# A change to a kernel

A Trainium2 kernel in raw Bass. Each change is traced through the code before it is run; then its result is given, and at the end why.

## The inputs

From the reference program:

~~~python
D_MODEL = 1024
BATCH = 1
SEQ = 256
DEPTH = 2
DEC_BATCH = 8
DEC_SEQ = 1
PAST_LEN = 2048
PAGE_SIZE = 128
TOK_WIDTH = 3 * D_MODEL // 4
MEM_WIDTH = D_MODEL // 4
MIX_WIDTH = TOK_WIDTH + MEM_WIDTH
MEM_HEADS = 4
MEM_HEAD_DIM = MEM_WIDTH // MEM_HEADS
N_MEM = 256
RWKV_HEAD_DIM = 64
RWKV_HEADS = TOK_WIDTH // RWKV_HEAD_DIM
RWKV_DECAY_RANK = 64
RWKV_A_RANK = 64
RWKV_GATE_RANK = 128
RWKV_GN_EPS = 64e-5
GLA_HEADS = 4
GLA_K_WIDTH = TOK_WIDTH // 2
GLA_DK = GLA_K_WIDTH // GLA_HEADS
GLA_DV = TOK_WIDTH // GLA_HEADS
GLA_GATE_RANK = 16
GLA_TAU = 16.0
GLA_CHUNK = 64
IN_COLS = 3 * TOK_WIDTH + MEM_WIDTH
N_GROUPS = 4
EXPERTS_PER_GROUP = 8
N_EXPERTS = N_GROUPS * EXPERTS_PER_GROUP
TOP_K_IN_GROUP = 2
EXPERT_FF = D_MODEL // 2
MOE_BLOCK = 128
N_RWKV_LAYERS = (DEPTH + 1) // 2
N_GLA_LAYERS = DEPTH // 2
NORM_EPS = 1e-6
kernel_name = 'hybrid_rwkv7_gla_memxattn_hmoe_step'
~~~

The reference program's inputs, by name, type and shape:

~~~text
x_prompt: float32 [1, 256, 1024]
x_sample: float32 [8, 1, 1024]
mem_prompt: float32 [1, 256, 1024]
state_rwkv_S: float32 [1, 8, 12, 64, 64]
state_rwkv_shift: float32 [1, 8, 1024]
state_gla_S: float32 [1, 8, 4, 96, 192]
cache_mem_k: float32 [2, 8, 256, 4, 64]
cache_mem_v: float32 [2, 8, 256, 4, 64]
norm_mix_g: float32 [2, 1024]
norm_ffn_g: float32 [2, 1024]
norm_mem_g: float32 [2, 1024]
norm_final_g: float32 [1024]
w_in: float32 [2, 1024, 2560]
w_out: float32 [2, 1024, 1024]
w_mem_kv: float32 [2, 1024, 512]
rw_mu: float32 [1, 6, 1024]
rw_w0: float32 [1, 768]
rw_w1: float32 [1, 1024, 64]
rw_w2: float32 [1, 64, 768]
rw_a0: float32 [1, 768]
rw_a1: float32 [1, 1024, 64]
rw_a2: float32 [1, 64, 768]
rw_g1: float32 [1, 1024, 128]
rw_g2: float32 [1, 128, 768]
rw_k_k: float32 [1, 768]
rw_k_a: float32 [1, 768]
rw_r_k: float32 [1, 12, 64]
rw_ln_g: float32 [1, 768]
rw_ln_b: float32 [1, 768]
gla_a1: float32 [1, 1024, 16]
gla_a2: float32 [1, 16, 384]
gla_ab: float32 [1, 384]
gla_norm_g: float32 [1, 192]
router_wg: float32 [2, 1024, 4]
router_bg: float32 [2, 4]
router_we: float32 [2, 1024, 32]
router_be: float32 [2, 32]
exp_w_up: float32 [2, 32, 1024, 1024]
exp_w_down: float32 [2, 32, 512, 1024]
~~~

## The kernel

This version passes the check below. Parts that the changes do not touch are left out, as marked.

~~~python
from contextlib import ExitStack
import numpy as np
import concourse.bass as bass
from concourse import mybir
ALU = mybir.AluOpType
ACT = mybir.ActivationFunctionType
F32 = mybir.dt.float32
I32 = mybir.dt.int32
U32 = mybir.dt.uint32
AXX = mybir.AxisListType.X
D = 1024
KT = D // 128
TP = 256
# ... lines 14 to 18 left out
C = 64
NCH = TP // C
PAIRS = TOK // 128
TILES = [(0, 128), (128, 128), (256, TS)]
# ... lines 23 to 26 left out
NE = 32
# ... lines 28 to 49 left out
def tiles_through(g):
    l = int(g >= CHUNKS[0])
    return FREE[l][g - CHUNKS[0] * l] + FREE[0][-1] * l
# ... lines 53 to 71 stand in the diff
def c_at(c, name, half):
    mine = [r for r in ORDER if ROUNDS[r[1]] == ROUNDS[name]]
    return 2 * mine.index((c, name)) + half + 1
C_TOTAL = 2 * NCH * sum(e == "dve" for e in ROUNDS.values())
C_ACT = 2 * NCH * sum(e == "act" for e in ROUNDS.values())
# ... lines 77 to 79 left out
def rest_at(it, name):
    steps = next(v for v in REST.values() if name in v)
    return len(steps) * it + steps.index(name)
# ... lines 83 to 88 left out
rw1 r_pe1 r_act1 r_dve1 ryw1
stored out_stored
vec_in vecT_ps vecT masks lora_in chunk_in0 chunk_in1 chunk_in2 pj_ps pj_out shift_stored
# ... lines 92 to 98 stand in the diff
        s = {n: ctx.enter_context(nc.semaphore(n)) for n in SEMS}
        def sb(name, cols, dt=F32, rows=128):
            return ctx.enter_context(nc.sbuf_tensor(name, [rows, cols], dt))
# ... lines 102 to 114 left out
        ident = sb("ident", 128)
        before = sb("before", 128)
# ... lines 117 to 122 left out
        vecT = sb("vecT", 90)
        dm = sb("dm", 7 * C)[:, :].rearrange("p (m n) -> p m n", m=7)
        upto = sb("upto", 128)
        block64 = sb("block64", 128)
# ... lines 127 to 131 left out
        arena = over["arena"]
        pos = [0]
        def carve(n):
            a = arena[:, pos[0]:pos[0] + n]
# ... lines 136 to 142 stand in the diff
        br = carve(36)
        lg = carve(3 * 36).rearrange("p (t n) -> p t n", t=3)
        g8 = carve(3 * 8).rearrange("p (t n) -> p t n", t=3)
# ... lines 146 to 181 left out
        ps = [ctx.enter_context(nc.psum_tensor(f"bank{i}", [128, 512], F32)) for i in range(8)]
# ... lines 183 to 207 left out
        b_ = Area(slot[1])
# ... lines 209 to 211 left out
        PT = b_.take(4 * 2 * TP).rearrange("p (h m t) -> p h m t", h=4, m=2)
# ... lines 213 to 219 left out
        b_ = Area(slot[1])
        Q += [k3(b_.take(PAIRS * T), PAIRS) for _ in range(3)]
        t_at = b_.at
        TT = [k3(b_.take(KT * T), KT) for _ in range(3)]
# ... lines 224 to 228 left out
        b_ = Area(slot[1], t_at)
        c_ = Area(arena, lora_at)
        t_ = Area(hT.rearrange("p k t -> p (k t)"))
# ... lines 232 to 240 stand in the diff
        SC = k3(hT.rearrange("p k t -> p (k t)")[:, 0:PAIRS * T], PAIRS)
        E2 = k3(hT.rearrange("p k t -> p (k t)")[:, 0:PAIRS * T], PAIRS)
        E1, E0 = (k3(h.rearrange("p t d -> p (t d)")[:, PAIRS * TP * n:PAIRS * TP * (n + 1)], PAIRS) for n in range(2))
        lam = sb("lam", PAIRS * NCH)[:, :].rearrange("p (q c) -> p q c", c=NCH)
# ... lines 245 to 259 left out
        h_ = Area(h.rearrange("p t d -> p (t d)"))
# ... lines 261 to 263 left out
        b_ = Area(slot[1])
# ... lines 265 to 289 left out
            def link(ins):
                n[0] += 1
                ins.then_inc(sem, 1)
                eng.wait_ge(sem, n[0])
            return link
        def load_up(sp, e, sl, l, sems):
            for u, sem in enumerate(sems):
# ... lines 297 to 308 left out
        def _(sp):
# ... lines 310 to 328 left out
            for l in range(DEPTH):
# ... lines 330 to 374 left out
                else:
                    sp.wait_ge(s["g_ps"], 10)
# ... lines 377 to 381 left out
                if l == 0:
                    for u in range(2):
                        sp.dma_start(state(O["sample_rwkv_S"])[u], wch[2][sample_rows[u], :]).then_inc(s["dec_out"], 16)
                if l == 0:
                    sp.wait_ge(s["t_dve"], T_MIXED)
                else:
                    sp.wait_ge(s["mixed"], 3)
# ... lines 389 to 394 left out
                sp.wait_ge(s["dec_out"], 32)
# ... lines 396 to 445 left out
        def _(pool):
            link = chain(pool, s["pool_chain"])
            link(pool.memset(ident[:, :], 0.0))
# ... lines 449 to 455 stand in the diff
            pool.iota(iota_rank[:, :], pattern=[[1, CAP + RROWS]], base=1, channel_multiplier=0, allow_small_or_imprecise_dtypes=True)
            pool.iota(iota_e[:, :], pattern=[[1, NE]], base=0, channel_multiplier=0, allow_small_or_imprecise_dtypes=True)
            pool.iota(iota_g[:, :], pattern=[[1, GROUPS], [0, NE // GROUPS]], base=0, channel_multiplier=0, allow_small_or_imprecise_dtypes=True)
            pool.memset(cst[:, 0:1], EPS)
            link(pool.memset(valid[:, :], 1.0))
            link(pool.affine_select(out=valid[:, 2:3], in_=valid[:, 2:3], compare_op=ALU.is_gt, fill=0.0, base=TS,
                                    pattern=[[0, 1]], channel_multiplier=-1))
            link(pool.memset(upto[:, :], 1.0))
# ... lines 464 to 471 stand in the diff
                return last
            link(select(0))
# ... lines 474 to 490 left out
            def mixer0():
# ... lines 492 to 495 left out
                pool.dma_start(shn[0:TS, :], A["state_rwkv_shift"][0]).then_inc(s["shift_in"], 16)
# ... lines 497 to 501 left out
                pool.wait_ge(s["shiftT_ps"], 1)
                pool.memset(cZ[0], 0.0).then_inc(s["c_zero"], 1)
# ... lines 504 to 513 stand in the diff
                        last = pool.tensor_tensor(out[:, i, :], a(i), b(i), op)
                    return last
                S, P_ = (lambda i: DS[:, i, :]), (lambda i: Dt[:, i, :])
                pool.wait_ge(s["t_dve"], 5)
                for c in range(NCH):
                    pool.tensor_tensor(lamI[c], m6(6), lam[:, :, c:c + 1].broadcast_to([128, PAIRS, C]), ALU.mult)
                for n, v in enumerate((vr, vk, vv, vkk, vb, E2)):
                    if n == 2:
# ... lines 522 to 542 stand in the diff
                pool.wait_ge(s["t_act"], T_STATE_OUT + 1)
                for u in range(2):
                    pool.dma_start(O["prompt_rwkv_S"][0, 0].rearrange("(q u) i j -> u i q j", u=2)[u], cZout[64 * u:64 * u + 64, :, :]).then_inc(s["out_stored"], 16)
                pool.memset(h[:, 2, :], 0.0).then_inc(s["h_zero"], 1)
            def mixer1():
                pool.wait_ge(s["sat_out"], 2)
                pool.dma_start(gS[0:96, :, :, :].rearrange("p b h e -> p (b h) e"), A["state_gla_S"][0].rearrange("b h d e -> d (b h) e")).then_inc(s["gla_in"], 16)
                for c in range(NCH):
                    pool.memset(gkn[c], 0.0)
                    pool.memset(gqz[c], 0.0)
                pool.memset(gqm, 0.0).then_inc(s["gla_zero"], 1)
                pool.wait_ge(s["g_dve"], 6)
# ... lines 555 to 557 left out
                pool.wait_ge(s["t_dve"], 14)
                rms(slice(0, 4))
                pool.wait_ge(s["t_dve"], 15)
                rms(slice(8, 9))
                pool.wait_ge(s["t_dve"], 16)
# ... lines 563 to 569 left out
            def write_rows(dst, row, n, s_nat, s_wr):
                pool.wait_ge(s_nat, n + 1)
                for strip in range(STRIPS):
                    pool.dma_start(dst[bass.ds(row, CAP), strip * DW:(strip + 1) * DW], ynat[strip * CAP:(strip + 1) * CAP, :]).then_inc(s_wr, 16)
            def gather_rows(src, index, k, s_done, buf):
                for t, (_, n) in enumerate(TILES):
                    pool.indirect_dma_start(buf[0:n, t, :], None, src, bass.IndirectOffsetOnAxis(ap=index[0:n, 2 * t + k:2 * t + k + 1], axis=0)).then_inc(s_done, 16)
            for l in range(DEPTH):
# ... lines 578 to 590 left out
                    pool.wait_ge(s[f"rcomb{l}"], 2)
                with pool.Else():
                    pool.nop()
# ... lines 594 to 603 stand in the diff
                pos = ORDER_T.index(t)
                c, m = TILES[t]
                pe.wait_ge(s["norm_h"], 3 * (n - 1) + pos + 1)
                for u, b in enumerate(H_BANKS[t]):
                    per = KT // len(H_BANKS[t])
                    for k in range(per):
                        last = pe.transpose(ps[b][:, m * k:m * (k + 1)], h[0:m, t, (per * u + k) * 128:(per * u + k + 1) * 128], ident[0:m, 0:m])
# ... lines 611 to 641 left out
            def keys_T(l):
                kvn = att[l][3]
                for hp in range(2):
                    for m in range(2):
                        last = pe.transpose(ps[2][:, 256 * hp + 128 * m:256 * hp + 128 * (m + 1)], kvn[:, m, 128 * hp:128 * (hp + 1)], ident[:, :])
                last.then_inc(s["kT_ps"], 1)
            def small_T():
                pe.wait_ge(s["consts"], 1)
# ... lines 650 to 656 stand in the diff
                memT = att[0][2]
                pe.wait_ge(s["mm_T"], KT)
# ... lines 659 to 683 left out
            def gates1():
                base = tn[0]
# ... lines 686 to 695 left out
            def attention(l):
# ... lines 697 to 705 left out
                if l == 0:
                    pe.wait_ge(s["vecT"], 1)
# ... lines 708 to 716 left out
                if l == 0:
                    other = memory1()
                    next(other)
                    pe.wait_ge(s["shift_in"], 16)
# ... lines 721 to 723 left out
                    last.then_inc(s["shiftT_ps"], 1)
# ... lines 725 to 739 left out
                if l == 1:
                    other = gates1()
                    pe.wait_ge(s["vec_in"], 16 * 9)
                    pe.transpose(ps[3][0:96, 504:508], vraw1[0:4, 0:96], ident[0:4, 0:4]).then_inc(s["vecT_ps"], 1)
# ... lines 744 to 747 left out
                pe.wait_ge(s["vecT"], l + 1)
# ... lines 749 to 781 left out
            def output(l, then=lambda: None, steps=range(KT - 2)):
                buf = list(begun)
                begun.clear()
                def logits(t):
                    c, m = TILES[t]
                    pe.wait_ge(s["hT"], HT[3] * (2 * l + 1) + HT[ORDER_T.index(t) + 1])
# ... lines 788 to 818 left out
            def head_sums(src, n):
                for q in range(PAIRS):
                    last = pe.matmul(ps[2 + q][:, 0:T], block64[:, :], src[:, q, :], start=True, stop=True)
                last.then_inc(s["sum_ps"], 1)
            def mixer0():
                def columns(xi, chunks, behind=lambda q: None):
                    pe.wait_ge(s["xj"], xi + 1)
                    q = 0
                    for w in chunks:
                        if (xi, w) == (5, 256):
                            pe.wait_ge(s["t_dve"], 4)
# ... lines 830 to 836 left out
                for xi, (w, m) in enumerate(((lw1, 64), (la1, 64), (lg1, 128))):
                    pe.wait_ge(s["xj"], xi + 1)
                    product(lambda k: w[:, k, :], m, lambda k: blended(xi)[:, k, :])
                base = tn[0]
                def decay_and_rate(q):
                    if q == 0:
                        pe.wait_ge(s["pj_out"], base - 1)
                    product(lambda k: lw2[0:64, 128 * q:128 * (q + 1)], 128, lambda k: w1o[0:64, :], kt=1)
                    product(lambda k: la2[0:64, 128 * q:128 * (q + 1)], 128, lambda k: a1o[0:64, :], kt=1)
                def gate(q):
                    if q == 0:
                        pe.wait_ge(s["lora_s"], 1)
                    product(lambda k: lg2[:, 128 * q:128 * (q + 1)], 128, lambda k: g1o, kt=1)
                    if q == 1:
                        pe.wait_ge(s["t_dve"], 1)
# ... lines 852 to 870 left out
                HEADS = [(half ^ u, q, u) for half in (1, 0) for q in range(3) for u in range(2)]
                def group(c, name, *terms):
                    n = ORDER.index((c, name))
                    for o in NEEDS.get(name, ()):
# ... lines 875 to 881 stand in the diff
                        for i, term in enumerate(terms):
                            for hf, q, u in two:
                                lt, rh = heads(term, u, 3 * hf + q)
                                last[hf] = pe.matmul(ps[2 * (n % 4) + hf][64 * u:64 * u + 64, C * q:C * (q + 1)], lt, rh,
                                                     start=(i == 0), stop=(i == len(terms) - 1))
                    for hf in range(2):
                        last[hf].then_inc(s["c_ps"], 1)
                I6 = dm[:, 6, :].unsqueeze(1).broadcast_to([128, PAIRS, C])
                pe.wait_ge(s["pj_out"], tn[0])
                pe.wait_ge(s["t_dve"], 5)
# ... lines 892 to 899 stand in the diff
                        sample_out()
                    if (c, name) == (0, "Bn"):
                        sample_vectors()
                    if (c, name) == (0, "Kn"):
# ... lines 904 to 911 stand in the diff
                        else:
# ... lines 913 to 923 stand in the diff
                head_sums(vL, 3)
                for hf, q, u in HEADS:
                    lt, rh = heads((cZ[NCH % 2], I6), u, 3 * hf + q)
                    last = pe.matmul(ps[hf][64 * u:64 * u + 64, C * q:C * (q + 1)], lt, rh, start=True, stop=True)
                last.then_inc(s["qn_ps"], 1)
                pe.wait_ge(s["t_act"], T_STATE_OUT + 1)
                first_steps(0)
                pe.wait_ge(s["t_dve"], 8)
# ... lines 932 to 936 left out
                pe.wait_ge(s["t_dve"], T_MIXED)
            def mixer1():
# ... lines 939 to 953 left out
                def outer(n):
                    if n > 0:
                        pe.wait_ge(s["g_dve"], 2 + n)
# ... lines 957 to 959 left out
                    last.then_inc(s["g_ps"], 1)
                base = tn[0] - 9
# ... lines 962 to 964 left out
                pe.wait_ge(s["pj_out"], base + 13)
                for i, rows in enumerate(SQ):
                    last = pe.matmul(ps[6][rows, 0:96], gk[0:96, i, TP:T], ident[0:96, 0:96], start=True, stop=True)
                last.then_inc(s["g_ps"], 1)
                rows_of(0, bufs[0])
                pe.wait_ge(s["pj_out"], base + 14)
                pe.wait_ge(s["g_dve"], 1)
# ... lines 972 to 976 left out
                pe.wait_ge(s["t_dve"], 13)
                pe.wait_ge(s["g_dve"], 6)
                for t in range(2):
                    for i in range(4):
                        last = pe.transpose(ps[2 + t][:, 96 * i:96 * (i + 1)], gkh[0:96, i, 128 * t:128 * (t + 1)], ident[0:96, 0:96])
                    last.then_inc(s["g_ps"], 1)
                for t in range(2):
# ... lines 984 to 986 left out
                    last.then_inc(s["g_ps"], 1)
# ... lines 988 to 990 left out
                last.then_inc(s["g_ps"], 1)
# ... lines 992 to 1002 left out
                def state(c):
# ... lines 1004 to 1006 left out
                    last.then_inc(s["g_ps"], 1)
                pe.wait_ge(s["pj_out"], base + 18)
                pe.wait_ge(s["g_act"], 3)
                pe.wait_ge(s["g_dve"], 8)
# ... lines 1011 to 1013 left out
                pe.wait_ge(s["g_dve"], 9)
                across(1, True).then_inc(s["g_ps"], 1)
# ... lines 1016 to 1018 left out
                pe.wait_ge(s["g_dve"], 10)
# ... lines 1020 to 1022 left out
                pe.wait_ge(s["g_dve"], 11)
                across(3, True).then_inc(s["g_ps"], 1)
                state(3)
                rows_of(1, bufs[1])
            def mixed_T(t):
                for k in range(6):
                    last = pe.transpose(ps[4 + k // 3][:, 128 * (k % 3):128 * (k % 3 + 1)], nat[t].rearrange("p i e -> p (i e)")[:, 128 * k:128 * (k + 1)], ident[:, :])
                last.then_inc(s["g_ps"], 1)
            def mixed_T_sample():
# ... lines 1032 to 1038 left out
                last.then_inc(s["g_ps"], 1)
            def finish1():
                pe.wait_ge(s["g_dve"], 12)
                pe.wait_ge(s["g_act"], 5)
                mixed_T(0)
                pe.wait_ge(s["g_dve"], 13)
# ... lines 1045 to 1048 left out
                pe.wait_ge(s["mixed"], 2)
                def rest():
                    pe.wait_ge(s["g_dve"], 15)
                    mixed_T(1)
                    pe.wait_ge(s["mixed"], 3)
# ... lines 1054 to 1083 left out
            pe.transpose(ps[6][:, 0:DEPTH * KT], vrawg[0:DEPTH * KT, :], ident[0:DEPTH * KT, 0:DEPTH * KT]).then_inc(s["memg_ps"], 1)
            memory_T()
            for l in range(DEPTH):
# ... lines 1087 to 1099 left out
                rank(ps[3][:, NE:2 * NE], 2, [(0, ones), (2, before)]).then_inc(s["rank_ps"], 1)
                pe.wait_ge(s["gates"], 3 * l + 3)
                rank(ps[2][:, 0:NE], 1, [(0, ones), (2, ones), (1, before)]).then_inc(s["rank_ps"], 1)
                base = NE * l
                pe.wait_ge(s["m_G"], base + 1)
                gather(s["m_xg_ps"])
                rank(ps[4][:, 0:NE], 1, [(0, ones), (2, ones), (1, ones)]).then_inc(s["rank_ps"], 1)
                pe.wait_ge(s["m_xn"], base + 1)
# ... lines 1108 to 1122 left out
                def sum_between(g):
                    def step(k):
                        n = k - 3
                        if n == 0:
                            pe.wait_ge(s["m_S4T"], quads + g + 1)
                            pe.wait_ge(s["m_nat"], base + 4 * g + 4)
# ... lines 1129 to 1150 left out
                def expert(e, sl, par, loaded, prev, between=lambda k: None, final=False):
                    pe.wait_ge(s["m_xs"], base + e + 1)
                    for k in range(KT):
# ... lines 1154 to 1160 left out
                        if k == 3 and not final:
                            pe.wait_ge(s["m_G"], base + e + 2)
                            gather(s["m_xg_ps"])
                        if k == 4 and not final:
                            pe.wait_ge(s["m_xn"], base + e + 2)
# ... lines 1166 to 1168 left out
                def quad(g, final=False):
                    at = [loads[1] + 32 * g, loads[0] + 32 * g + 16, loads[1] + 32 * g + 16, loads[0] + 32 * g + 32]
                    prev = (0, 1, loads[0] + 32 * g)
                    for j in range(4):
                        sl = 1 - j % 2
                        between = (sum_between(g - 1), lambda k: None, places_between(g), lambda k: None)[j]
# ... lines 1175 to 1219 left out
        def _(act):
            link = chain(act, s["act_chain"])
            def norm_scale(n, t):
                _, m = TILES[t]
# ... lines 1224 to 1231 left out
            def copy_hT(n, t):
                c, m = TILES[t]
                for u, b in enumerate(H_BANKS[t]):
                    per = KT // len(H_BANKS[t])
                    act.wait_ge(s["hT_ps"], HT[3] * (n - 1) + HT[ORDER_T.index(t)] + u + 1)
# ... lines 1237 to 1248 left out
            def out(dst, m, n=T, func=ACT.Copy, **kw):
                act.wait_ge(s["pj_ps"], tn[0] + 1)
                act.activation(dst, ps[tn[0] % 2][0:m, 0:n], func, **kw).then_inc(s["pj_out"], 1)
                tn[0] += 1
            def attention(l):
# ... lines 1254 to 1286 left out
                for hd in range(4):
                    act.wait_ge(s["pT_ps"], 4 * l + hd + 1)
                    act.copy(PT[:, hd].rearrange("p m t -> p (m t)"), ps[4 + hd][:, :]).then_inc(s["pT"], 1)
# ... lines 1290 to 1310 left out
                else:
                    act.wait_ge(s["vecT"], 2)
# ... lines 1313 to 1321 left out
            def mixer0():
                act.wait_ge(s["sat_out"], 1)
                act.wait_ge(s["vecT"], 1)
# ... lines 1325 to 1329 left out
                act.activation(g1o, g1o, ACT.Identity, scale=0.5, bias=cst[:, 6:7]).then_inc(s["lora_s"], 1)
# ... lines 1331 to 1339 left out
                act.wait_ge(s["t_dve"], 2)
                act.wait_ge(s["shift_stored"], 32)
                act.activation(E1, SC[:, :, 0:TP], ACT.Exp, scale=-DECAY).then_inc(s["t_act"], 1)
                r_and_gate(3)
                act.activation(E0, SC[:, :, 0:TP], ACT.Exp, scale=DECAY).then_inc(s["t_act"], 1)
                act.wait_ge(s["t_act"], 2)
                act.activation(E2[:, :, TP:T], vld[:, :, TP:T], ACT.Exp, scale=-DECAY, bias=cst[:, 7:8])
                act.activation(E2[:, :, 0:TP], vld[:, :, 0:TP], ACT.Exp, scale=-DECAY, bias=cst[:, 5:6]).then_inc(s["t_act"], 1)
                for q in range(4, PAIRS):
                    r_and_gate(q)
                act.wait_ge(s["t_dve"], 3)
                link(act.activation(vL, vL, ACT.Ln, scale=2.0 ** 32))
                act.activation(vL, vL, ACT.Exp, scale=-0.5, bias=cst[:, 3:4]).then_inc(s["t_act"], 1)
                for q in range(PAIRS):
                    out(vv[:, q, :], 128)
                act.wait_ge(s["qn_ps"], 2)
# ... lines 1356 to 1363 stand in the diff
                    to = vL[:, :, C * c:C * (c + 1)] if name == "Y" else dst[name][c % 2]
                    if (c, name) == (NCH - 1, "Y"):
# ... lines 1366 to 1369 left out
                        last.then_inc(s["t_act"], 1)
                    for hf in range(2):
                        act.wait_ge(s["c_ps"], c_ps_at(c, name, hf))
                        b = ps[2 * (ORDER.index((c, name)) % 4) + hf][:, 0:3 * C].rearrange("p (q n) -> p q n", q=3)
                        act.copy(to[:, 3 * hf:3 * hf + 3, :], b).then_inc(s["c_act"], 1)
# ... lines 1375 to 1377 left out
                last.then_inc(s["t_act"], 1)
                act.wait_ge(s["sum_ps"], 4)
# ... lines 1380 to 1382 left out
                act.activation(TT[1][:, 3:PAIRS, :], TT[1][:, 3:PAIRS, :], ACT.Exp, scale=-0.5).then_inc(s["t_act"], 1)
            def mixer1():
                act.wait_ge(s["sat_out"], 2)
                out(gk[0:96, 0, :], 96)
                act.wait_ge(s["t_dve"], 10)
                link(act.activation(ge[0:96], ge[0:96], ACT.Exp, scale=-1.0))
                act.activation(ge[0:96], ge[0:96], ACT.Ln, bias=ones[0:96, 0:1]).then_inc(s["t_act"], 1)
                for i in range(1, 3):
                    out(gk[0:96, i, :], 96)
                act.wait_ge(s["t_dve"], 11)
                act.activation(gdec[0:96], gl[0:96, :, TP:T], ACT.Exp).then_inc(s["t_act"], 1)
                out(gk[0:96, 3, :], 96)
                out(gvS, 128, n=192)
                act.wait_ge(s["t_dve"], 12)
# ... lines 1397 to 1399 left out
                act.activation(ge[0:96, :, 0:TP], ge[0:96, :, 0:TP], ACT.Exp).then_inc(s["t_act"], 1)
                act.wait_ge(s["t_act"], 10)
                act.activation(gT2[0:96], gT2[0:96], ACT.Exp, scale=-1.0).then_inc(s["t_act"], 1)
# ... lines 1403 to 1406 left out
                act.wait_ge(s["gla_zero"], 1)
                for t in range(2):
                    act.wait_ge(s["g_ps"], 6 + t)
# ... lines 1410 to 1412 left out
                    last.then_inc(s["g_act"], 1)
# ... lines 1414 to 1419 left out
                act.wait_ge(s["g_ps"], 10)
                act.copy(goS, ps[7][:, 0:192]).then_inc(s["g_act"], 1)
                act.wait_ge(s["t_dve"], 13)
# ... lines 1423 to 1425 left out
                def rows_out(t, g):
                    act.wait_ge(s["g_ps"], g)
                    for u in range(2):
                        last = act.copy(flat(nat[t])[:, 384 * u:384 * (u + 1)], o[t][u][:, 0:384])
                    last.then_inc(s["g_act"], 1)
# ... lines 1431 to 1435 left out
                def mixed_out(t, g):
                    act.wait_ge(s["g_ps"], g)
                    for u in range(2):
                        last = act.copy(mixedT[:, 3 * u:3 * u + 3, 128 * t:128 * (t + 1)], ps[4 + u][:, 0:384].rearrange("p (k n) -> p k n", k=3))
                    last.then_inc(s["mixed"], 1)
                mixed_out(0, 17)
                act.wait_ge(s["g_ps"], 18)
                act.copy(mixedT[:, 0:6, TP:T], ps[6][:, 0:6 * TS].rearrange("p (k b) -> p k b", k=6)).then_inc(s["mixed"], 1)
                mixed_out(1, 19)
            for l in range(DEPTH):
# ... lines 1446 to 1455 left out
                base = NE * l
# ... lines 1457 to 1494 left out
        def _(dve):
            link = chain(dve, s["dve_chain"])
            def norm(n, t):
                _, m = TILES[t]
                dve.wait_ge(s["gain_loaded"], 16 * n)
                dve.wait_ge(s["norm_rs"], 3 * (n - 1) + ORDER_T.index(t) + 1)
# ... lines 1501 to 1507 left out
            def route_tile(l, t):
                m = TILES[t][1]
                dve.wait_ge(s["logit_ps"], 3 * l + ORDER_T.index(t) + 1)
# ... lines 1511 to 1537 left out
            def gates(l):
                link(dve.tensor_tensor(gt[:, :, 0:4], lg[:, :, 0:4], m8[:, :, 0:1].broadcast_to([128, 3, 4]), ALU.subtract))
                dve.tensor_tensor(gt[:, :, 4:5], m8e[:, :, 1:2], m8e[:, :, 0:1], ALU.subtract).then_inc(s["logits"], 1)
# ... lines 1541 to 1574 left out
            def mark(ins, name, value):
                ins.then_inc(s[name], 1)
                dve.wait_ge(s[name], value)
            def setup():
                dve.wait_ge(s["vecT_ps"], 2)
# ... lines 1580 to 1596 stand in the diff
                link(dve.memset(sq[:, 0:1], 0.0))
            def attention(l):
                mem, gmem, memT, kvn, kT, qT, qs, smx, snx, ssm, srs, sc_s, sp_s, spT = att[l]
                for hd in range(4):
                    dve.wait_ge(s["sc_ps"], 4 * l + hd + 1)
                    link(dve.tensor_reduce(smx[:, 2 * hd:2 * hd + 2], ps[4 + hd][:, :].rearrange("p (t m) -> p t m", t=2), AXX, ALU.max))
                    mark(dve.tensor_scalar(snx[:, 2 * hd:2 * hd + 2], smx[:, 2 * hd:2 * hd + 2], -0.125, None, ALU.mult), "sc_max", 4 * l + hd + 1)
# ... lines 1604 to 1608 left out
                if l == 0:
                    dve.wait_ge(s["shiftT_ps"], 1)
# ... lines 1611 to 1617 left out
                    mark(dve.tensor_copy(vecT[0:96, 0:4], ps[3][0:96, 504:508]), "vecT", 2)
# ... lines 1619 to 1662 left out
            def mixer0():
# ... lines 1664 to 1666 left out
                def blend(i, j):
# ... lines 1668 to 1672 left out
                    last.then_inc(s["xj"], 1)
# ... lines 1674 to 1680 left out
                mark(dve.tensor_tensor(vL, vkk, vkk, ALU.mult), "t_dve", 1)
# ... lines 1682 to 1684 left out
                dve.wait_ge(s["xj"], 6)
# ... lines 1686 to 1690 left out
                mark(dve.tensor_tensor(vld[:, :, pc], SC[:, :, pc], vld[:, :, pc], ALU.subtract), "t_dve", 2)
                dve.wait_ge(s["sum_ps"], 1)
# ... lines 1693 to 1700 left out
                mark(dve.tensor_tensor(T0, T0, vec(V_RK), ALU.mult), "t_dve", 4)
                dve.wait_ge(s["t_act"], 4)
# ... lines 1703 to 1709 left out
                mark(dve.tensor_tensor(vk[:, :, pc], vk[:, :, pc], E0, ALU.mult), "t_dve", 5)
                dve.wait_ge(s["sum_ps"], 2)
                for q in range(PAIRS):
                    dve.wait_ge(s["pj_out"], 40 + q)
# ... lines 1714 to 1744 stand in the diff
                        elif name == "Z":
                            for q in range(3 * hf, 3 * hf + 3):
                                last = dve.scalar_tensor_tensor(out=cZ[1 - p][:, q, :], in0=cZ[p][:, q, :], scalar=lam[:, q, c:c + 1], in1=b[:, q - 3 * hf, :],
                                                                op0=ALU.mult, op1=ALU.add)
                        else:
# ... lines 1750 to 1760 stand in the diff
                for q in range(PAIRS):
                    link(dve.scalar_tensor_tensor(out=T0[:, q, :], in0=ps[2 + q][:, 0:T], scalar=-1.0 / 64, in1=vL[:, q, :], op0=ALU.mult, op1=ALU.add))
                mark(dve.memset(sq[:, 0:1], 0.0), "t_dve", 7)
                mark(dve.tensor_tensor(T1, T0, T0, ALU.mult), "t_dve", 8)
# ... lines 1765 to 1768 left out
                for n, done in enumerate((("half_rs", 1), ("t_act", 7))):
                    half = slice(3 * n, 3 * n + 3)
# ... lines 1771 to 1776 left out
            def mixer1():
# ... lines 1778 to 1784 left out
                mark(dve.scalar_tensor_tensor(out=g96(ge), in0=g96(gl), scalar=-1.0, in1=g96(gl), op0=ALU.mult, op1=ALU.max), "t_dve", 10)
                dve.wait_ge(s["t_act"], 8)
                link(dve.scalar_tensor_tensor(out=g96(gl), in0=g96(gl), scalar=0.0, in1=g96(ge), op0=ALU.min, op1=ALU.subtract))
                mark(dve.tensor_scalar(g96(gl), g96(gl), 1.0 / 16, None, ALU.mult), "t_dve", 11)
# ... lines 1789 to 1802 left out
                dve.wait_ge(s["g_ps"], 1)
                dve.tensor_tensor(gkm, ps[6][:, 0:96].unsqueeze(1).broadcast_to([128, TS, 96]), mb.unsqueeze(2).broadcast_to([128, TS, 96]),
                                  ALU.mult).then_inc(s["g_dve"], 1)
                dve.wait_ge(s["gla_in"], 16)
                dve.wait_ge(s["gla_zero"], 1)
                dve.tensor_copy(gqm[0:96].rearrange("p h b n -> p h (b n)")[:, :, 0:232:33], gq[0:96, :, TP:T]).then_inc(s["g_dve"], 1)
                dve.wait_ge(s["t_act"], 10)
# ... lines 1810 to 1815 left out
                dve.wait_ge(s["t_act"], 11)
                mark(dve.tensor_tensor(gk[0:96, :, 0:TP], gk[0:96, :, 0:TP], gT2[0:96], ALU.mult), "t_dve", 13)
                for m in range(4):
                    dve.wait_ge(s["g_ps"], 2 + m)
# ... lines 1820 to 1824 left out
                for t in range(2):
                    dve.wait_ge(s["g_ps"], 8 + t)
                    mark(dve.tensor_tensor(gatt[t], ps[4 + t][:, :].rearrange("p (i n) -> p i n", i=4), bu.unsqueeze(1).broadcast_to([128, 4, 128]), ALU.mult),
                         "g_dve", 7 + t)
                def new_state(c, g):
                    dve.wait_ge(s["g_ps"], g)
# ... lines 1831 to 1838 left out
                def squares(t):
                    dve.wait_ge(s["g_act"], 4 + t)
# ... lines 1841 to 1859 left out
                dve.wait_ge(s["g_act"], 3)
                mark(dve.tensor_tensor_reduce(sq[:, 0:192], goS, goS, 1.0, 0.0, ALU.mult, ALU.add, gss[:, 8:9]), "t_dve", 15)
# ... lines 1862 to 1893 left out
            for l in range(DEPTH):
# ... lines 1895 to 1897 left out
                base = NE * l
# ... lines 1899 to 1902 left out
                dve.wait_ge(s["m_xg_ps"], base + 1)
                xn_out(s["m_xn"])
                onehot(1, 0, s["m_G"])
                dve.wait_ge(s["m_xT_ps"], base + 1)
# ... lines 1907 to 2019 left out
~~~

## The check

Each version is built for the chip and then run in the instruction-level simulator with its race detector on. The run must end, and the outputs must be finite and agree with the reference within bounds. A version can fail by a data race, a semaphore race, a deadlock, NaN or inf, wrong values, a read of memory that it has not written, or a refusal by the build. The simulator fills memory that was never written with NaN and refuses most reads of bytes that still belong to an earlier tile. The race detector takes semaphore waits and drains, with what follows from them, as order. Queue order serves between TensorE's matmuls and transposes, except in the row-tile case below; on another engine it does not order a compute instruction's write after an earlier compute instruction's read, whatever the distance. It also counts as data races, when nothing orders them, two engines on one PSUM bank and 32-partition quadrant, reads included; two matmuls from different row tiles of one tiling mode into one bank and quadrant; and two Pool instructions in which different Q7 cores both read or both write the same 16 partitions, the cores being counted from each operand's start partition. A wait on an engine's compute instruction covers its earlier compute instructions. Most reads of SBUF or PSUM bytes last written under another tensor's name are refused, padding included.

## Change 1, to the kernel above

~~~diff
--- before.py
+++ after.py
@@ -53,19 +53,18 @@
 BANK = [0, 1, 2, 0, 1, 2, 0, 1, 0, 0, 1] + [g % 3 for g in range(CHUNKS[1])]
 def bank_user(g):
     return max((k for k in range(g) if BANK[k] == BANK[g]), default=None)
-ROUNDS = {"N": "act", "NT": "dve", "Bn": "act", "Kn": "act", "Vn": "act", "X2": "act", "X2T": "act", "MT": "dve", "U1": "dve", "UT1": "dve",
-          "X4": "act", "X4T": "act", "PT": "dve", "U2": "dve", "UT2": "dve", "RHS": "act", "X8T": "act", "QT": "dve", "U3": "dve", "UT3": "dve",
-          "W1": "act", "U4": "dve", "UT4": "dve", "W2": "act", "U5": "dve", "SA": "act", "Z": "dve", "Y": "act"}
+ROUNDS = {"N": "dve", "NT": "dve", "Bn": "act", "Kn": "act", "Vn": "act", "X2": "act", "X2T": "act", "MT": "dve", "U1": "dve",
+          "X4": "act", "X4T": "act", "PT": "dve", "U2": "dve", "RHS": "act", "X8T": "act", "QT": "dve", "U3": "dve",
+          "W1": "act", "S0": "act", "H1": "dve", "H2": "dve", "H3": "dve", "Z": "dve", "Y": "act"}
 def weave():
-    early = ["N", "NT", "Bn", "Kn", "Vn", "X2", "X2T", "MT", "U1", "UT1", "X4", "X4T", "PT", "U2", "UT2", "X8T", "RHS", "QT", "U3", "UT3"]
-    steady = [(0, "W1"), (1, "N"), (1, "NT"), (0, "U4"), (0, "UT4"), (1, "Bn"), (1, "Kn"), (0, "W2"), (1, "Vn"), (1, "X2"), (0, "U5"), (1, "X2T"),
-              (1, "MT"), (0, "SA"), (1, "U1"), (1, "UT1"), (0, "Z"), (1, "X4"), (1, "X4T"), (0, "Y"), (1, "PT"), (1, "U2"), (1, "UT2"), (1, "X8T"), (1, "RHS"),
-              (1, "QT"), (1, "U3"), (1, "UT3")]
+    early = ["N", "NT", "Bn", "Kn", "Vn", "X2", "X2T", "MT", "U1", "X4", "X4T", "PT", "U2", "X8T", "QT", "U3", "RHS"]
+    steady = [(0, "W1"), (1, "N"), (1, "NT"), (0, "S0"), (1, "Bn"), (1, "Kn"), (0, "H1"), (1, "X2"), (1, "X2T"), (0, "H2"), (1, "Vn"), (1, "MT"),
+              (0, "H3"), (1, "U1"), (1, "X4"), (1, "X4T"), (0, "Z"), (1, "PT"), (1, "U2"), (1, "X8T"), (0, "Y"), (1, "QT"), (1, "U3"), (1, "RHS")]
     kept = ("Bn", "Kn", "PT", "QT")
     seq = [(0, n) for n in early]
     for c in range(NCH - 1):
         seq += [(c + d, n) for d, n in steady if not (c + d == NCH - 1 and n in kept)]
-    return seq + [(NCH - 1, n) for n in ("W1", "Bn", "Kn", "U4", "UT4", "PT", "QT", "W2", "U5", "SA", "Z", "Y")]
+    return seq + [(NCH - 1, n) for n in ("W1", "Bn", "S0", "Kn", "H1", "PT", "H2", "QT", "H3", "Z", "Y")]
 ORDER = weave()
 def c_ps_at(c, name, half):
     return 2 * ORDER.index((c, name)) + half + 1
@@ -92,7 +91,7 @@
 mm_in mm_ss mm_rs memg_in memg_ps memg mm_T_ps mm_T mm_T1 kv_stored kv1_stored
 kT_ps kT sc_ps sc_max sc_exp sc_prob pT_ps pT at_ps at_out
 cache_k cache_v qn_ps qn qb_ps s_score sT_ps s_max s_exp s_prob spT_ps spT sat_ps sat_nat satT_ps sat_out
-shift_in shiftT_ps shiftT xj lora_e lora_s t_dve t_act sum_ps g_ps g_act g_dve gla_zero mixed c_ps c_dve c_act c_start c_pool c_zero dec_out gla_in
+shift_in shiftT_ps shiftT xj lora_e lora_s t_dve t_act sum_ps g_ps g_act g_dve gla_zero mixed c_ps c_dve c_act c_start c_zero dec_out gla_in
 half_rs half_mixed dec_in dec_mul dec_sum dec_half dec_vec x_out act_chain dve_chain pool_chain""".split()
 def build(nc, A, O, dbg=None):
     with ExitStack() as ctx:
@@ -136,7 +135,7 @@
             pos[0] += n
             return a
         sq = carve(D)
-        mlow, mup, moff1, moff2 = (sq[:, 128 * n:128 * (n + 1)] for n in range(1, 5))
+        mlow, mup, moff = (sq[:, 128 * n:128 * (n + 1)] for n in range(1, 4))
         st = carve(16)
         mm_st = arena[:, 1024 + 8:1024 + 16]
         wr = carve(KT * 36).rearrange("p (k n) -> p k n", k=KT)
@@ -232,9 +231,8 @@
         h_ = Area(h.rearrange("p t d -> p (t d)"))
         two = lambda area: [k3(area.take(PAIRS * C), PAIRS) for _ in range(2)]
         cX4, cX4T = (two(t_) for _ in range(2))
-        cNf = two(h_)
-        cN, cN1, cN2, cNT, cX2, cX2T, cBn, cKn, cVn = (two(b_) for _ in range(9))
-        cUa, cUb, cUTa, cUTb, cQT = (two(c_) for _ in range(5))
+        cN, cNo, cNT, cX2, cX2T, cBn, cKn, cVn = (two(b_) for _ in range(8))
+        cUa, cUb, cQT = (two(c_) for _ in range(3))
         cZout = k3(c_.take(PAIRS * C), PAIRS)
         g_ = Area(gain)
         cZ = two(g_)
@@ -449,7 +447,7 @@
             link(pool.affine_select(out=ident[:, :], in_=ident[:, :], compare_op=ALU.not_equal, fill=1.0, base=0,
                                     pattern=[[-1, 128]], channel_multiplier=1))
             pool.memset(ones[:, :], 1.0)
-            pool.memset(sq[:, 640:1024], 0.0)
+            pool.memset(sq[:, 512:1024], 0.0)
             link(pool.memset(before[:, :], 1.0))
             link(pool.affine_select(out=before[:, :], in_=before[:, :], compare_op=ALU.is_gt, fill=0.0, base=0,
                                     pattern=[[1, 128]], channel_multiplier=-1))
@@ -464,8 +462,7 @@
             link(pool.affine_select(out=upto[:, :], in_=upto[:, :], compare_op=ALU.is_ge, fill=0.0, base=0,
                                     pattern=[[1, 128]], channel_multiplier=-1))
             pool.iota(mlow[:, :], pattern=[[1, 8], [0, 16]], base=0, channel_multiplier=0, allow_small_or_imprecise_dtypes=True)
-            pool.iota(moff1[:, :], pattern=[[1, 4], [0, 32]], base=0, channel_multiplier=0, allow_small_or_imprecise_dtypes=True)
-            pool.iota(moff2[:, :], pattern=[[1, 2], [0, 64]], base=0, channel_multiplier=0, allow_small_or_imprecise_dtypes=True)
+            pool.iota(moff[:, :], pattern=[[1, 2], [0, 64]], base=0, channel_multiplier=0, allow_small_or_imprecise_dtypes=True)
             def select(l):
                 for b in range(TS):
                     last = pool.tensor_copy(sel[l][:, b, :], ident[0:TS, b:b + 1].broadcast_to([TS, 128]))
@@ -504,10 +501,6 @@
                 row = lambda v: Dv[:, v, :].unsqueeze(1).broadcast_to([DROWS, 8, 64])
                 col = lambda a, i: a[:, i].unsqueeze(2).broadcast_to([DROWS, 8, 64])
                 m6 = lambda n: dm[:, n, :].unsqueeze(1).broadcast_to([128, PAIRS, C])
-                def off_blocks(c):
-                    pool.wait_ge(s["c_act"], c_at(c, "N", 1))
-                    pool.tensor_tensor(cN1[c % 2], cNf[c % 2], m6(2), ALU.mult)
-                    pool.tensor_tensor(cN2[c % 2], cNf[c % 2], m6(3), ALU.mult).then_inc(s["c_pool"], 1)
                 def pieces(half, out, a, b, op):
                     for n in range(4):
                         i = slice(32 * half + 8 * n, 32 * half + 8 * n + 8)
@@ -522,21 +515,18 @@
                         pool.wait_ge(s["pj_out"], 45)
                     last = pool.tensor_copy(Ds[:, n, :].rearrange("p (b q) -> p q b", b=TS), v[:, :, TP:T])
                 last.then_inc(s["dec_vec"], 1)
-                off_blocks(0)
                 pool.wait_ge(s["dec_in"], 32)
                 pool.wait_ge(s["qn"], 2)
                 for half in range(2):
                     pieces(half, Dt, S, lambda i: row(3), ALU.mult).then_inc(s["dec_half"], 1)
                 pool.wait_ge(s["dec_half"], 2)
                 link(pieces(0, DS, S, lambda i: row(5), ALU.mult))
-                off_blocks(1)
                 link(pieces(1, DS, S, lambda i: row(5), ALU.mult))
                 for half in range(2):
                     pool.wait_ge(s["dec_sum"], half + 1)
                     link(pieces(half, Dt, lambda i: row(4), lambda i: col(Dsa, i), ALU.mult))
                     link(pieces(half, DS, S, P_, ALU.subtract))
                     link(pieces(half, Dt, lambda i: row(1), lambda i: col(Dv[:, 2, :], i), ALU.mult))
-                    off_blocks(half + 2)
                     pieces(half, DS, S, P_, ALU.add).then_inc(s["dec_half"], 1)
                     pool.wait_ge(s["dec_half"], 2 * half + 3)
                     pieces(half, Dt, S, lambda i: row(0), ALU.mult).then_inc(s["dec_half"], 1)
@@ -594,10 +584,9 @@
                 norm_scale(2 * l + 3)
                 if l == 0:
                     select(1).then_inc(s["consts"], 1)
-        NEEDS = {"X2": ("NT",), "X2T": ("NT",), "U1": ("X2T", "NT"), "UT1": ("X2T", "NT"), "X4": ("X2T",), "X4T": ("X2T",),
-                 "U2": ("X4T", "U1"), "UT2": ("X4T", "U1"), "X8T": ("X4T",), "U3": ("X8T", "U2"), "UT3": ("X8T", "U2"),
-                 "W1": ("U3",), "U4": ("W1", "UT3"), "UT4": ("W1", "UT3"), "W2": ("U4",), "U5": ("W2", "UT4"),
-                 "RHS": ("Vn", "MT"), "SA": ("RHS", "U5"), "Y": ("SA", "PT", "QT"), "Z": ("SA", "Bn", "Kn")}
+        NEEDS = {"X2": ("NT",), "X2T": ("NT",), "U1": ("X2T", "NT"), "X4": ("X2T",), "X4T": ("X2T",), "U2": ("X4T", "U1"), "X8T": ("X4T",),
+                 "U3": ("X8T", "U2"), "W1": ("U3",), "RHS": ("Vn", "MT"), "S0": ("RHS", "U3"), "H1": ("S0", "W1"), "H2": ("H1",), "H3": ("H2",),
+                 "Y": ("H3", "PT", "QT"), "Z": ("H3", "Bn", "Kn")}
         @block.tensor
         def _(pe):
             def transpose_h(n, t):
@@ -650,7 +639,7 @@
                 pe.wait_ge(s["vec_in"], 16 * 8)
                 pe.transpose(ps[7][:, 0:90], vraw[0:90, :], ident[0:90, 0:90]).then_inc(s["vecT_ps"], 1)
                 pe.wait_ge(s["memg"], 1)
-                for n, m in enumerate((mlow, moff1, moff2)):
+                for n, m in enumerate((mlow, moff)):
                     last = pe.transpose(ps[6][:, 128 * n:128 * (n + 1)], m[:, :], ident[:, :])
                 last.then_inc(s["vecT_ps"], 1)
             def memory0():
@@ -875,7 +864,6 @@
                         pe.wait_ge(s["c_" + ROUNDS[o]], c_at(c, o, 1))
                     if n >= 4:
                         was = ORDER[n - 4]
-                        was = (was[0], "NT") if was[1] == "N" else was
                         pe.wait_ge(s["c_" + ROUNDS[was[1]]], c_at(*was, 1))
                     last = [None, None]
                     for two in zip(HEADS[0::2], HEADS[1::2]):
@@ -892,8 +880,8 @@
                 for c, name in ORDER:
                     cc = slice(C * c, C * (c + 1))
                     cA, cB, cK, cR, cV = (v[:, :, cc] for v in (vkk, vb, vk, vr, vv))
-                    N, N1, N2, NT, X2, X2T, X4, X4T, Bn, Kn, Vn, QT, Ua, Ub, UTa, UTb, Z = (
-                        t[c % 2] for t in (cN, cN1, cN2, cNT, cX2, cX2T, cX4, cX4T, cBn, cKn, cVn, cQT, cUa, cUb, cUTa, cUTb, cZ))
+                    N, No, NT, X2, X2T, X4, X4T, Bn, Kn, Vn, QT, Ua, Ub, Z = (
+                        t[c % 2] for t in (cN, cNo, cNT, cX2, cX2T, cX4, cX4T, cBn, cKn, cVn, cQT, cUa, cUb, cZ))
                     if (c, name) == (0, "NT"):
                         pe.wait_ge(s["t_dve"], T_SCALED)
                     if (c, name) == (NCH - 1, "Y"):
@@ -904,8 +892,6 @@
                         pe.wait_ge(s["qn"], 2)
                     if name == "U1":
                         pe.wait_ge(s["c_start"], c + 1)
-                    if name == "W1":
-                        pe.wait_ge(s["c_pool"], c + 1)
                     if name == "RHS":
                         if c == 0:
                             pe.wait_ge(s["c_zero"], 1)
@@ -913,11 +899,11 @@
                             pe.wait_ge(s["c_dve"], c_at(c - 1, "Z", 1))
                     group(c, name, *{
                         "N": ((cA, cB),), "NT": ((cB, cA),), "Bn": ((cB, lamI[c]),), "Kn": ((cK, lamI[c]),), "Vn": ((cV, I6),),
-                        "X2": ((N, NT),), "X2T": ((NT, N),), "MT": ((cK, cA),), "U1": ((X2T, Ua),), "UT1": ((Ua, X2T),),
-                        "X4": ((X2T, X2),), "X4T": ((X2, X2T),), "PT": ((cB, cR),), "U2": ((X4T, Ub),), "UT2": ((Ub, X4T),),
-                        "X8T": ((X4, X4T),), "QT": ((cK, cR),), "U3": ((X2T, Ua),), "UT3": ((Ua, X2T),), "W1": ((N1, Ub),),
-                        "U4": ((UTb, X2),), "UT4": ((X2, UTb),), "W2": ((N2, Ua),), "U5": ((UTa, X4),),
-                        "RHS": ((cA, Z), (N, Vn)), "SA": ((Ub, X4T),), "Y": ((Z, cR), (X2T, NT), (Vn, QT)), "Z": ((Bn, X2T), (Kn, Vn))}[name])
+                        "X2": ((N, NT),), "X2T": ((NT, N),), "MT": ((cK, cA),), "U1": ((X2T, Ua),),
+                        "X4": ((X2T, X2),), "X4T": ((X2, X2T),), "PT": ((cB, cR),), "U2": ((X4T, Ub),),
+                        "X8T": ((X4, X4T),), "QT": ((cK, cR),), "U3": ((X2T, Ua),), "W1": ((No, Ub),),
+                        "RHS": ((cA, Z), (N, Vn)), "S0": ((Ub, X4T),), "H1": ((X2, X4),), "H2": ((X2, X2T),), "H3": ((X2, X4T),),
+                        "Y": ((Z, cR), (X2T, NT), (Vn, QT)), "Z": ((Bn, X2T), (Kn, Vn))}[name])
                 pe.wait_ge(s["c_dve"], c_at(NCH - 1, "Z", 1))
                 pe.wait_ge(s["c_act"], c_at(NCH - 1, "Y", 1))
                 pe.wait_ge(s["t_act"], T_STATE_OUT)
@@ -1356,8 +1342,7 @@
                 for u in range(2):
                     last = act.copy(Dv[sample_rows[u], :, :].rearrange("p v j -> p (v j)"), ps[6 + u][sample_rows[u], 0:6 * C])
                 last.then_inc(s["qn"], 1)
-                dst = {"N": cNf, "Bn": cBn, "Kn": cKn, "Vn": cVn, "X2": cX2, "X2T": cX2T, "X4": cX4, "X4T": cX4T, "X8T": cX2T, "W1": cX2, "W2": cX4,
-                       "RHS": cX4T, "SA": cX2T}
+                dst = {"Bn": cBn, "Kn": cKn, "Vn": cVn, "X2": cX2, "X2T": cX2T, "X4": cX4, "X4T": cX4T, "X8T": cX2T, "W1": cX2, "RHS": cX4T, "S0": cX4}
                 for c, name in ORDER:
                     if ROUNDS[name] != "act":
                         continue
@@ -1580,17 +1565,16 @@
                 link(dve.tensor_copy(vecT[:, :], ps[7][:, 0:90]))
                 link(dve.tensor_scalar(nvec[:, :], vecT[:, 48:60], 0.5, None, ALU.mult))
                 link(dve.tensor_scalar(vecT[:, 66:72], vecT[:, 66:72], 0.5, None, ALU.mult))
-                for n, m in enumerate((mlow, moff1, moff2)):
+                for n, m in enumerate((mlow, moff)):
                     link(dve.tensor_tensor(m[:, :], ps[6][:, 128 * n:128 * (n + 1)], m[:, :], ALU.is_equal))
-                mark(dve.tensor_copy(block64[:, :], moff2[:, :]), "vecT", 1)
+                mark(dve.tensor_copy(block64[:, :], moff[:, :]), "vecT", 1)
             def masks_():
                 link(dve.tensor_tensor(mup[:, :], mlow[:, :], before[:, :], ALU.mult))
-                link(dve.tensor_tensor(moff2[:, :], block64[:, :], moff1[:, :], ALU.subtract))
-                link(dve.tensor_tensor(moff1[:, :], moff1[:, :], mlow[:, :], ALU.subtract))
-                for m in (mlow, moff1, moff2):
+                link(dve.tensor_tensor(moff[:, :], block64[:, :], mlow[:, :], ALU.subtract))
+                for m in (mlow, moff):
                     link(dve.tensor_tensor(sq[:, 0:128], m[:, :], upto[:, :], ALU.mult))
                     link(dve.tensor_tensor(m[:, :], m[:, :], sq[:, 0:128], ALU.subtract))
-                for n, m in enumerate((mlow, mup, moff1, moff2, before, upto, ident)):
+                for n, m in enumerate((mlow, mup, moff, moff, before, upto, ident)):
                     for u in range(2):
                         rows = slice(64 * u, 64 * u + 64)
                         dve.tensor_copy(dm[rows, n, :], m[rows, 64 * u:64 * u + 64])
@@ -1714,31 +1698,26 @@
                     last = dve.tensor_tensor(vld[:, q, :], ps[2 + q][:, 0:T], vv[:, q, :], ALU.mult)
                 mark(last, "t_dve", 6)
                 m3 = lambda n, k=3: dm[:, n, :].unsqueeze(1).broadcast_to([128, k, C])
-                adds = {"U1": (cUb, cUa), "UT1": (cUTb, cUTa), "U2": (cUa, cUb), "UT2": (cUTa, cUTb), "U3": (cUb, cUa), "UT3": (cUTb, cUTa),
-                        "U4": (cUa, cUb), "UT4": (cUTa, cUTb), "U5": (cUb, cUa)}
-                masks = {"MT": (cN, 4), "PT": (cNT, 5), "QT": (cQT, 5)}
+                adds = {"U1": (cUb, cUa), "U2": (cUa, cUb), "U3": (cUb, cUa), "H1": (cX2T, cX4), "H2": (cX4T, cX4), "H3": (cX2T, cX4)}
+                masks = {"NT": (cNT, 1), "MT": (cN, 4), "PT": (cNT, 5), "QT": (cQT, 5)}
                 dve.wait_ge(s["c_zero"], 1)
                 def sample_sum(n):
                     i = slice(32 * (n % 2), 32 * (n % 2) + 32)
                     dve.wait_ge(s["dec_half"], (1, 2, 4, 6)[n])
                     mark(dve.tensor_reduce((Dsa if n < 2 else Dy)[:, i], Dt[:, i, :], AXX, ALU.add), "dec_sum", n + 1)
-                between = {(0, "U4"): 0, (1, "PT"): 1, (2, "UT4"): 2, (3, "U5"): 3}
+                between = {(0, "H1"): 0, (1, "PT"): 1, (2, "H1"): 2, (3, "H2"): 3}
                 for c, name in ORDER:
                     if ROUNDS[name] != "dve":
                         continue
                     p = c % 2
-                    if name == "NT":
-                        dve.wait_ge(s["c_act"], c_at(c, "N", 1))
-                        for hf in range(2):
-                            b = ps[2 * (ORDER.index((c, "N")) % 4) + hf][:, 0:3 * C].rearrange("p (q n) -> p q n", q=3)
-                            dve.tensor_tensor(cN[p][:, 3 * hf:3 * hf + 3, :], b, m3(0), ALU.mult)
                     for hf in range(2):
                         dve.wait_ge(s["c_ps"], c_ps_at(c, name, hf))
                         b = ps[2 * (ORDER.index((c, name)) % 4) + hf][:, 0:3 * C].rearrange("p (q n) -> p q n", q=3)
                         pp = slice(3 * hf, 3 * hf + 3)
                         tt = lambda o, a, b_, op: dve.tensor_tensor(o[p][:, pp, :], a, b_, op)
-                        if name == "NT":
-                            last = tt(cNT, b, m3(1), ALU.mult)
+                        if name == "N":
+                            tt(cN, b, m3(0), ALU.mult)
+                            last = tt(cNo, b, m3(2), ALU.mult)
                         elif name in masks:
                             o, m = masks[name]
                             last = tt(o, b, m3(m), ALU.mult)
@@ -1750,11 +1729,9 @@
                             o, a = adds[name]
                             last = tt(o, b, a[p][:, pp, :], ALU.add)
                         mark(last, "c_dve", c_at(c, name, hf))
-                    if (c, name) == (0, "NT") or (name == "UT4" and c < NCH - 1):
-                        n = 0 if name == "NT" else c + 1
-                        dve.tensor_tensor(cUTa[n % 2], cN[n % 2], m3(6, 6), ALU.add)
-                        dve.tensor_tensor(cUa[n % 2], cNT[n % 2], m3(6, 6), ALU.add).then_inc(s["c_start"], 1)
-                        dve.wait_ge(s["c_start"], n + 1)
+                    if name == "NT":
+                        dve.tensor_tensor(cUa[p], cNT[p], m3(6, 6), ALU.add).then_inc(s["c_start"], 1)
+                        dve.wait_ge(s["c_start"], c + 1)
                     if (c, name) in between:
                         sample_sum(between[c, name])
                 dve.wait_ge(s["sum_ps"], 3)
~~~

### Trace

1. The diff, hunk by hunk.
- `ROUNDS`, `weave`: N moves to DVE. UT1 to UT4, U4, U5, W2 and SA go. S0 (ACT) and H1, H2, H3 (DVE) come. `ORDER` shrinks, which alters `c_ps`, `c_act`, `c_dve` numbering and PSUM bank pairs.
- `SEMS`: `c_pool` goes.
- `sq` slices: three masks (`mlow`, `mup`, `moff`) at columns 128 to 511; the memset now starts at 512.
- Areas: `cNf`, `cN1`, `cN2`, `cUTa`, `cUTb` go, `cNo` comes; later buffers and `cZout` move down.
- Pool: one iota fewer; `off_blocks` and its four calls go.
- `NEEDS`, PE transposes into `ps[6]`, the PE `was` rule, operand table, and W1's wait on `c_pool`.
- ACT `dst`. DVE setup, masks, `adds`, `masks`, `between`, the N branch, and the `c_start` position.

2. Is every round present once per chunk? `ROUNDS` has 24 names. `early` has 17 and the seven others are W1, S0, H1, H2, H3, Z, Y. `steady` has 7 entries with d=0 and 17 with d=1. For the last chunk Bn, Kn, PT, QT are skipped in `steady` and reappear in the tail of 11. The total is 96, with 12 DVE and 12 ACT names, so `C_TOTAL` = `C_ACT` = 2*4*12 = 96. Every `c_at` lookup finds its entry.

3. Does the algebra hold? `group` computes lt.T @ rh. W1 is `(No, Ub)`, so `cX2` = No^T Ub. S0 is `(Ub, X4T)` = Ub^T RHS in `cX4`. H1 is `(X2, X4)` plus `cX4`: S0 + W S0 with W = Ub^T No. H2 takes H1 from `cX2T` and writes `cX4T`; H3 takes `cX4T` and writes `cX2T`; both add `cX4`. The result is S0 + W S0 + W²S0 + W³S0. `No` is strictly lower in 16-blocks, four per 64, so W⁴ = 0 and the sum is exact. The old U update, U + U N1^T U, has the same plus sign. Y and Z read `X2T`, which is H3. Values close.

4. Are the masks right? `moff` is iota `[[1, 2], [0, 64]]`, so `is_equal` with its transpose gives 64-blocks, copied to `block64`. Then `moff` = `block64` - `mlow`, taken while `mlow` is still the full 16-block mask, and `mup` is formed before that. The loop strips the upper part with `upto`. All steps are linked. `dm` index 2 is `moff`; index 3 repeats it and no printed changed line uses it. Indices 4, 5 and 6 keep `before`, `upto`, `ident`. Columns 512:640 of `sq`, once `moff2`, are now written by the Pool memset, so no written hole remains there. `vecT_ps` still reaches 2.

5. PSUM reuse. Pairs are `2*(n%4)`. N(0) has n=0, and Vn(0) at n=4 waits `c_dve` at N(0), second half. Only DVE reads N's banks now, so dropping the N-to-NT substitution is sound. In N, `tt(cN, ...)` and `tt(cNo, ...)` precede the mark on the second, and a wait on it covers the first. At the end QT, H3, Z, Y have n=92, 93, 94, 95: banks 0/1, 2/3, 4/5, 6/7. Could `sample_out`, called before group Y, hit a bank still being read? Group Z has already waited for H3, which on `c_dve` covers QT and H2 as well. Z and Y fall on the same pairs as before (112 mod 4 and 96 mod 4 are both 0).

6. RAW on PE operands. X2 needs NT; N is earlier on `c_dve`, so `cN` is covered. W1 needs U3, which covers N and thus `cNo`; the removed `c_pool` wait has no writer left to guard. H1 needs S0 and W1, both ACT. H2 needs H1, H3 needs H2, Z needs H3, Bn, Kn, and Y needs H3, PT, QT. X8T needs X4T, and X4 precedes it on ACT. RHS(1) waits Z(0), which is earlier in `steady`. U1 waits `c_start` c+1.

7. WAR and WAW inside a chunk. X8T (ACT) writes `cX2T` after PE's U1, X4, X4T; its `c_ps` covers those reads. H1 (DVE) overwrites `cX2T` after U3 read it, and PE had waited for X8T. S0 (ACT) overwrites `cX4` after X8T. DVE reads `cX4` in H1 only after `c_ps` of H1, behind PE's `c_act` wait for S0. H2 overwrites `cX4T` after S0 read RHS. H3 overwrites `cX2T` after H2. MT overwrites `cN` after X2 and X2T in both lists. PT overwrites `cNT` after the start add, waited through `c_start`.

8. Across chunks, for c=1 into c=3: N(3) rewrites `cN[1]` and `cNo[1]` in the trip that begins with W1(2), after RHS(1) and W1(1). NT(3) rewrites `cNT[1]` after Y(1). X4(3) by ACT follows H3(1), which PE's Z(1) waited for. The start add is now made right after NT(c) instead of late in the previous chunk; `cUa[p]` was last read by U3(c-2). `cUb[p]` is rewritten by U1(c) after S0(c-2). These close.

9. Does the earlier DVE start of N(0) hit old data? Previously DVE waited `c_act`, which followed ACT's `qn_ps` wait; now it waits only for `c_ps` N(0). `cN` and `cNo` start at `t_at`, over `TT`. DVE has passed `sum_ps` 2. PE's N follows `pe.wait_ge(s["pj_out"], tn[0])`, so the projections and ACT's copies are done. Pool's copies read `vr, vk, vv, vkk, vb, E2`; the first five are still operands during the rounds, and `E2` is in `hT`. `cX4` in `hT` is written by ACT, still after `qn_ps` 2.

10. Moved buffers. `cBn` slot 0 moves to t_at+3840, within `TT[2]` if T is 264. ACT writes it after `c_ps` of Bn(0), and PE waited `T_SCALED` at NT(0) just before, so the older DVE accesses preceding that mark are ordered. `cZout` moves from offset 3840 to 2304 past `lora_at`. Its next overwriter and that wait are in left-out lines, so its lifetime cannot be fully checked.

11. Pool without `off_blocks`: is a lost wait needed? Pool still waits `dec_in` 32 and `qn` 2. ACT signals `qn` after PE work behind NT(0), stronger than PE's N(0). The remaining DS and Dt pieces are linked or waited through `dec_half`.

12. Deadlock. `sample_sum` 0 to 3 sit at (0,H1), (1,PT), (2,H1), (3,H2) and need `dec_half` 1, 2, 4, 6. Pool needs `dec_sum` 1 before 3 and 4, and `dec_sum` 2 before 5 and 6. Pool no longer waits on the rounds, so no cycle forms. DVE and ACT both follow `ORDER`, and every `NEEDS` entry precedes its user.

13. Legality. H adds have one PSUM and one SBUF input, fp32 throughout; the Trainium skill's PSUM page limits VectorE to one tensor from PSUM, which holds. Space only shrinks.

14. No fault is found. The riskiest access is DVE's H3 write of `cX2T`, with its read of ACT's `cX4`; it is closed by `"H3": ("H2",)`, `"H1": ("S0", "W1")` and the `c_ps` wait. The residual risk is the moved `cZout` and left-out users of the arena. The forecast is a pass.

Verdict before the run: it passes the check (chance of passing: 82 in 100).

### Result

The version passed the check. It also gave the right result on a Trainium2 chip.

## Why change 1 passed

A near version read memory that it had not written, or went out of bounds:

~~~text
RuntimeError: Attempt to read data for sbuf tensor arena (id: 12) accessed memory that's partially uninitialized
~~~

From that version to this one:

~~~diff
--- before.py
+++ after.py
@@ -448,5 +448,5 @@
                                     pattern=[[-1, 128]], channel_multiplier=1))
             pool.memset(ones[:, :], 1.0)
-            pool.memset(sq[:, 640:1024], 0.0)
+            pool.memset(sq[:, 512:1024], 0.0)
             link(pool.memset(before[:, :], 1.0))
             link(pool.affine_select(out=before[:, :], in_=before[:, :], compare_op=ALU.is_gt, fill=0.0, base=0,
~~~

The easiest place to break is the scratch row `sq`. Before the change, `moff2` was `sq[:, 128 * n:128 * (n + 1)]` with n=4, columns 512 to 639. `pool.iota(moff2[:, :], ...)` gave them their first write, and `pool.memset(sq[:, 640:1024], 0.0)` covered columns 640 to 1023. The change leaves only `mlow, mup, moff` in columns 128 to 511 and drops that iota, so those 128 columns lose their writer. The widened `pool.memset(sq[:, 512:1024], 0.0)` supplies it.

The near version differs only in starting that memset at 640. Its message names `arena`, from which `sq = carve(D)` is cut, and "partially uninitialized" memory. The rule, from the check, is that a read of memory not written is a fault. The reading instruction is not named.

The new arithmetic also holds. `No` is strictly lower over four 16-blocks, so H1 to H3 complete S0 + W S0 + W²S0 + W³S0 exactly. Their reuse of `cX2T`, `cX4T` and `cX4` is ordered by `"H1": ("S0", "W1")`, `"H2": ("H1",)`, `"H3": ("H2",)` and the `c_ps` waits. The version passed and gave the right result on a chip; the near version has no chip run shown.

The trace in hindsight. Step 4 decided it: it noted that columns 512:640 of `sq`, "once `moff2`, are now written by the Pool memset", which is what the near version's run turns on. Recounting confirms 24 names, 12 on each engine, 96 groups, and `cZout` moved from offset 3840 to 2304. Step 12 has a false phrase: "Pool no longer waits on the rounds". Pool keeps `pool.wait_ge(s["qn"], 2)`, which step 11 itself places behind NT(0), its `dec_sum` waits, which DVE marks inside its round loop after (0,H1) and (1,PT), and later `pool.wait_ge(s["t_act"], T_STATE_OUT + 1)`; what went is the direct wait on `c_act`. Step 14 ranks H3's write of `cX2T` as riskiest. Step 10 left the lifetime of `cZout` open on left-out lines; the pass settles it for the simulator's check.

To carry over. When a change removes a named slice of a shared scratch tensor together with its initialising write, check that other writes cover whatever is later read of those columns.
